# A change to a kernel

A Trainium2 kernel in raw Bass. Each change is traced through the code before it is run; then its result is given, and at the end why.

## The inputs

From the reference program:

~~~python
D_MODEL = 2048
BATCH = 1
SEQ = 256
DEPTH = 1
MIX_WIDTH = D_MODEL
DIFF_WIDTH = MIX_WIDTH // 2
MLA_WIDTH = MIX_WIDTH - DIFF_WIDTH
DH_DIFF = 64
DV_DIFF = 2 * DH_DIFF
H_DIFF = DIFF_WIDTH // DV_DIFF
QK_NOPE = 128
QK_ROPE = 64
QK_HEAD = QK_NOPE + QK_ROPE
V_MLA = 128
H_MLA = MLA_WIDTH // V_MLA
Q_LORA = 512
KV_LORA = 256
ROPE_THETA = 10000.0
D_FF = ((8 * D_MODEL + 3 * 256 - 1) // (3 * 256)) * 256
REL_BUCKETS = 32
REL_MAX_DIST = 128
Q_BLOCK = 128
EPS = 1e-6
Q_DIFF_COLS = H_DIFF * 2 * DH_DIFF
K_DIFF_COLS = H_DIFF * 2 * DH_DIFF
V_DIFF_COLS = H_DIFF * DV_DIFF
IN_COLS = Q_DIFF_COLS + K_DIFF_COLS + V_DIFF_COLS + Q_LORA + KV_LORA + QK_ROPE
N_MEM = 256
BRANCH_W = 1024
N_BRANCH = 3
CHUNK = 128
SG_GROUPS = 8
SG_GROUP_W = BRANCH_W // SG_GROUPS
SSM_GROUP_W = 16
SSM_GROUPS = BRANCH_W // SSM_GROUP_W
SSM_STATE = 64
XA_HEADS = 4
XA_HEAD_DIM = BRANCH_W // XA_HEADS
N_IN = 7 * BRANCH_W + N_BRANCH * D_MODEL
DT_MIN = 1e-3
DT_MAX = 1e-1
EIG_CLIP = 1e-4
def setup_inputs(seed=0):
    out = dict(first_inputs(seed))
    for name, value in second_inputs(seed + 1).items():
        if name != "x":
            out[name + "_2"] = value
    return out
def setup_inputs(seed=0):
    import zlib
    import numpy as np
    out = dict(_drawn_inputs(seed))
    spreads = {}
    factors = {'g_norm1': 8.0,
     'g_q_diff': 8.0,
     'g_k_diff': 8.0,
     'lambda_vecs': 8.0,
     'g_subln': 23.774,
     'g_q_a': 8.0,
     'g_kv_a': 8.0,
     'g_q_mla': 8.0,
     'g_k_mla': 8.0,
     'g_norm2': 7.068,
     'mem_norm_g_2': 41.711,
     'sg_ln_g_2': 42.456,
     'sg_ln_b_2': 64.0,
     'ssm_a_re_2': 64.0,
     'ssm_a_im_2': 26.352,
     'ssm_log_dt_2': 27.616,
     'ssm_b_re_2': 35.032,
     'ssm_b_im_2': 37.008,
     'ssm_c_re_2': 36.416,
     'ssm_c_im_2': 37.72,
     'glu_w_2': 27.0,
     'glu_b_2': 64.0,
     'pre_norm_g_2': 4.963,
     'post_norm_g_2': 8.0,
     'sg_w_2': 2.723,
     'sg_b_2': 8.0,
     'ssm_d_2': 8.0}
    for name, (base, spread) in spreads.items():
        noise = np.random.default_rng([zlib.crc32(name.encode()), seed]).standard_normal(out[name].shape)
        drawn = base * np.exp(spread * noise) if base else spread * noise
        out[name] = __import__('jax').numpy.asarray(drawn.astype(out[name].dtype))
    for name, factor in factors.items():
        out[name] = (out[name] * factor).astype(out[name].dtype)
    return out
~~~

## The kernel

This version passes the check below. Parts that the changes do not touch are left out, as marked.

~~~python
from contextlib import ExitStack, contextmanager
import numpy as np
import concourse.bass as bass
from concourse import mybir
F32 = mybir.dt.float32
F32R = mybir.dt.float32r
ALU = mybir.AluOpType
ACT = mybir.ActivationFunctionType
AXX = mybir.AxisListType.X
P = 128
SEQ = 256
TT = SEQ // P
D = 2048
KD = D // P
W = 512
EPS = 1e-6
HD = 8
# ... lines 18 to 22 left out
RING = 4
AW = 2 * W
# ... lines 25 to 28 left out
TWO_PI = (6.28125, 1.9350051879882812e-03, 3.0199159819568e-07)
ROUND = 12582912.0
ROWS = {}
_at = 0
for _name, _n in (("c", 16), ("g_norm1", 16), ("g_norm2", 16), ("mem_g", 16), ("pre_g", 16),
                  ("g_q_a", 4), ("g_kv_a", 2), ("g_subln", 1), ("g_q_diff", 1), ("g_k_diff", 1),
                  ("g_q_mla", 1), ("g_k_mla", 1), ("sg_b", 8), ("ssm_d", 8)):
    ROWS[_name] = (_at, _n)
    _at += _n
NROWS = _at
WIDE_ROWS = {"c": "c", "g_norm1": "g_norm1", "g_norm2": "g_norm2", "mem_g": "mem_norm_g_2", "pre_g": "pre_norm_g_2"}
ROW_DMAS = len(ROWS) - len(WIDE_ROWS) + 2
SMALL_DMAS = 8
S0 = "gggg"
S1 = "gagagaga"
A4 = "aaaa"
A8 = "aaaaaaaa"
C_Q = ("gaga", "gaga", "gg")
IN_ORDER = (6, 7, 0, 1, 2, 3, 4, 5)
G8 = "gggggggg"
B2 = "bbg" * 8
# ... lines 50 to 56 stand in the diff
QUARTERS = 4
TAU = 64
PHASE_BLOCKS = SEQ // TAU
LEAD = 4
DOWN2 = 40
DOWN1_END = 32 + 64 + 10 + 32 + 6 * 16 + 4 * 12
XG_END, BR0_END, BR2_END, GLU_END, F_END, OUT_END = 112, 160, 208, 216, 264, 296
TILES = (["bx0", "bx1", "bx2", "bx3", "B0", "B1", "B2", "B3", "C0", "C1", "C2", "C3", "G0", "G1", "z0", "z1", "z2", "z3",
          "read0", "q0", "q1", "s0", "w0", "s1", "q2", "o0", "w1", "s2", "q3", "o1", "w2", "s3", "o2", "w3", "o3", "read1",
          "a0", "a1", "a2", "a3", "read2", "x0", "x1", "x2", "x3", "read3", "y00", "y01", "y10", "y11", "b0", "b1", "b2", "b3",
          "m0", "m1", "m2", "m3", "m4", "m5", "m6", "m7"])
TILE = {name: k for k, name in enumerate(TILES)}
LINKS = {('pool', 'diff'): 2}
def in_width(b):
    return W if b < 7 else IN1 - 7 * W
class Place:
    SERIES = ("raw", "ring", "fold", "unit", "block", "chunk", "ada", "head", "norm", "tanh", "high", "link")
    def __init__(self, engine, name, link):
        self.engine, self.name, self.sem = engine, name, link
        self.n = dict.fromkeys(self.SERIES, 0)
        self.i, self.per = None, {}
# ... lines 78 to 95 left out
    def loop(self, key, count, **per):
        if self.sem is not None:
            per["link"] = LINKS.get((self.name, key), 0)
        before = dict(self.n)
# ... lines 100 to 103 left out
        for s in self.SERIES:
            if s == "link" and self.n[s] - before[s] != per.get(s, 0):
                raise AssertionError(("LINK", self.name, key, self.n[s] - before[s]))
            assert self.n[s] - before[s] == per.get(s, 0), (self.name, key, s, self.n[s] - before[s])
            self.n[s] = before[s] + count * per.get(s, 0)
def build(nc, t, out):
    ctx = ExitStack()
    with ctx:
        def sb(name, shape, dt=F32, stack=ctx):
            return stack.enter_context(nc.sbuf_tensor(name, shape, dt))
# ... lines 114 to 119 left out
        x_hi = sb("x_hi", [P, KD, SEQ], F32R)
        x_lo = sb("x_lo", [P, KD, SEQ], F32R)
# ... lines 122 to 133 left out
        mod_cols = sb("mod_cols", [P, 4, KD])
        comb = sb("comb", [P, 3, KD])
        c_act = sb("c_act", [P, 3, KD])
# ... lines 137 to 155 left out
        with ExitStack() as ph:
            x_tok = sb("x_tok", [P, TT, D], stack=ph)
            m_tok = sb("m_tok", [P, TT, D], stack=ph)
            ring = sb("ring", [P, RING, AW], stack=ph)
            k_tok = sb("k_tok", [P, TT, BW], stack=ph)
            junk0 = sb("junk0", [P, D], stack=ph)
            acc_b = sb("acc_b", [P, AW], stack=ph)
            b_rows = sb("b_rows", [96, P], stack=ph)
            v_rows = sb("v_rows", [NROWS, P], stack=ph)
            lv_rows = sb("lv_rows", [P, 4, 64], stack=ph)
            rb_rows = sb("rb_rows", [32, HD], stack=ph)
            rb_wide = sb("rb_wide", [32, P], stack=ph)
            onehot = sb("onehot", [32, W], stack=ph)
            rb_line = sb("rb_line", [P, W], stack=ph)
            sm = sb("ssm_rows", [32, 24, P], stack=ph)
            ldt = sb("ldt", [32, 2], stack=ph)
        with ExitStack() as ph:
            proj = sb("proj", [P, TT, IN1], stack=ph)
            qm = proj[:, :, 0:1536]
            kvm = proj[:, :, 1536:3584]
            kpe = proj[:, :, 3840:3904]
# ... lines 177 to 183 stand in the diff
            q_pe = sb("q_pe", [P, TT, HD, 64], stack=ph)
            sb("beside_folds", [P, 640], stack=ph)
            c_lo = sb("c_lo", [P, 6, SEQ], F32R, stack=ph)
            with ExitStack() as q:
                squares = sb("squares", [P, 2, D], stack=q)
            bias_t = sb("bias_t", [P, HD, TT, SEQ], stack=ph)
        scaled_mla = lg[:, :, 1, 0:2 * P].rearrange("p s (a n) -> p s a n", a=TT)
        with ExitStack() as ph:
            x1 = sb("x1", [P, TT, D], stack=ph)
            xn = sb("xn", [P, TT, D], stack=ph)
# ... lines 194 to 200 stand in the diff
            y_x = y_ax[:, 2048:4096].rearrange("p (a n) -> p a n", a=TT)
            x1_back = y_ax[:, :].rearrange("p (a n) -> p a n", a=TT)
            uT = sb("uT", [P, 8, SEQ], stack=ph)
            cT = sb("cT", [P, 2, 8, P], stack=ph)
            sgT = sb("sgT", [P, 8, P], stack=ph)
            glu_row = sgT[:, :, :].rearrange("p a b -> p (a b)")
            with ExitStack() as q:
                bT = sb("bT", [P, 2, 8, P], stack=q)
                phase = sb("phase", [P, 2, 2, 8, TAU], stack=q)
            m_lo = sb("m_lo", [P, KD, SEQ], F32R, stack=ph)
            decay = sb("decay", [P, 2, 8, TAU], stack=ph)
            gel = sb("gel", [P, 2, SEQ], stack=ph)
            with ExitStack() as q:
                prep = sb("prep", [P, 8 * BW], stack=q)
            with ExitStack() as q:
                q_T = sb("q_T", [P, 2, W], stack=q)
                x_w = sb("x_w", [P, 2, W], stack=q)
                x_wT = sb("x_wT", [P, 2, W], stack=q)
            with ExitStack() as q:
                yo_hi = sb("yo_hi", [P, 8, SEQ], F32R, stack=q)
                yo_lo = sb("yo_lo", [P, 8, SEQ], F32R, stack=q)
            out_t = sb("out_t", [P, TT, D], stack=ph)
            with ExitStack() as q:
                yb_hi = sb("yb_hi", [P, 8, SEQ], F32R, stack=q)
                yb_lo = sb("yb_lo", [P, 8, SEQ], F32R, stack=q)
            with ExitStack() as q:
                m_hi = sb("m_hi", [P, KD, SEQ], F32R, stack=q)
            st = sb("st", [P, 2 * D], stack=ph)
            states = st[:, :].rearrange("p (b r j t) -> p b r j t", b=PHASE_BLOCKS, r=2, t=TAU)
        ln_rows = gate_row[:, :].rearrange("p (k n) -> p k n", k=2)
        prep_t = [prep[:, k * 512:(k + 1) * 512].rearrange("p (j h) -> p j h", h=16) for k in range(2)]
        prep_b = [prep[:, 6 * BW + k * 512:6 * BW + (k + 1) * 512].rearrange("p (j h) -> p j h", h=16) for k in range(2)]
        prep_c = [prep[:, 7 * BW + k * 512:7 * BW + (k + 1) * 512].rearrange("p (f n) -> p f n", n=64) for k in range(2)]
        wide_b = [prep[:, (2 + k) * BW:(3 + k) * BW] for k in range(2)]
# ... lines 235 to 241 stand in the diff
        x1_dram = nc.dram_tensor("x1_kept", (P, TT * D), F32, kind="Internal").ap()
        landed = [sem(f"landed{i}") for i in range(SLOTS)]
        ring_landed = [sem(f"ring_landed{i}") for i in range(RING)]
        ring_used = sem("ring_used")
        raw_used, hi_ready, units_multiplied = sem("raw_used"), sem("hi_ready"), sem("units_multiplied")
        pair_taken = [sem("pair0_taken"), sem("pair1_taken")]
        tile_full, tile_high = sem("tile_full"), sem("tile_high")
        tile_free = [sem("tile0_free"), sem("tile1_free")]
        chunks_turned, chunks_high, chunks_taken = sem("chunks_turned"), sem("chunks_high"), sem("chunks_taken")
        ada_summed, ada_taken = sem("ada_summed"), sem("ada_taken")
        norm_asked, norm_given = sem("norm_asked"), sem("norm_given")
        tanh_ready, tanh_used = sem("tanh_ready"), sem("tanh_used")
        act_link, dve_link, pool_link = sem("act_link"), sem("dve_link"), sem("pool_link")
        c_in, wide_rows_in = sem("c_in"), sem("wide_rows_in")
        rows_in, mem_in, x_in, small_in, gate_b_in = (sem(n) for n in ("rows_in", "mem_in", "x_in", "small_in", "gate_b_in"))
        consts_set, c_tanh = sem("consts_set"), sem("c_tanh")
        mem_scaled, x_scaled, comb_set = sem("mem_scaled"), sem("x_scaled"), sem("comb_set")
        line_summed, line_set, line_out, bias_in = (sem(n) for n in ("line_summed", "line_set", "line_out", "bias_in"))
        heads_spread = sem("heads_spread")
        lam_dots, lam_exp = sem("lam_dots"), sem("lam_exp")
# ... lines 262 to 265 left out
        head_out, head_scaled, head_oT, head_high, head_done = (sem("head_" + n) for n in ("out", "scaled", "oT", "high", "done"))
# ... lines 267 to 279 left out
            sem(n) for n in ("merged_set", "post_in", "x1_back_in", "out_squared", "out_set", "stored"))
        def rows_view(w):
            return w.rearrange("(k p) n -> p k n", p=P)
        def tok_view(x):
            return x.rearrange("(a p) n -> p a n", p=P)
        def pair(p):
            return psum[:, 2 * p:2 * p + 2, :]
        block = ctx.enter_context(nc.Block())
        @block.sync
        def _(sp):
            pl = Place(sp, "sp", None)
            views = {n: rows_view(t[n]) for n in (
                "w_ada", "w_in", "w_q_b", "w_kv_b", "w_out", "w_gate", "w_up", "w_down", "xa_wk", "xa_wv",
                "w_in_2", "glu_w", "w_branch", "w_out_2")}
            def walk(name, k, c, width=W):
                while True:
                    yield name, k, c, width
                    k += 2
            def load(seg, src=None):
                for kind in seg:
                    k, c = pl.n["fold"] % KD, pl.n["fold"] // KD * AW
# ... lines 301 to 307 stand in the diff
                    s = pl.slot("raw", SLOTS)
                    sp.wait_ge(raw_used, pl.at("raw", 1))
                    if kind == "a":
                        sp.dma_start(raw[:, s, :, :].rearrange("p a n -> p (a n)"),
                                     views["w_ada"][:, k, c:c + AW]).then_inc(landed[s], 16)
                        pl.step("fold")
                    else:
                        name, k, c, width = next(src)
                        sp.dma_start(raw[:, s, :, 0:width], views[name][:, k:k + 2, bass.ds(c, width)]).then_inc(landed[s], 16)
                    pl.step("raw")
            def first_weights():
                for name, c in (("xa_wk", 0), ("xa_wv", 0), ("xa_wk", W), ("xa_wv", W)):
                    for k in range(0, KD, 2):
                        yield name, k, c, W
                for b in IN_ORDER:
                    for k in range(0, KD, 2):
                        yield "w_in", k, b * W, in_width(b)
            ahead = first_weights()
            load("bbbbgggg", ahead)
            load("b" * KD)
            for m in range(3):
                load(B2, ahead)
            load(G8 + N0, ahead)
            for b in range(1, 6):
                load(B7, ahead)
            load("gbgbgb" + "g" * 9, ahead)
            load(A4)
            for b in range(3):
                load(C_Q[b], walk("w_q_b", 0, b * W, W))
            for b in range(4):
                load("g", walk("w_kv_b", 0, b * W, W))
# ... lines 339 to 347 stand in the diff
                load(S1 + S1, walk("w_gate", 0, b * W, W))
                load(S0 + S0, walk("w_up", 0, b * W, W))
            with pl.loop("ffn", 2, raw=16) as i:
                load(S0 + S0, walk("w_gate", 0, (i + 4) * W, W))
                load(S0 + S0, walk("w_up", 0, (i + 4) * W, W))
            with pl.loop("down", 2, raw=24) as i:
                load("g" * 12, walk("w_down", 0, i * 2 * W, W))
                load("g" * 12, walk("w_down", 0, i * 2 * W + W, W))
            with pl.loop("ffn2", 5, raw=16) as i:
                load(S0 + S0, walk("w_gate", 0, (i + 6) * W, W))
                load(S0 + S0, walk("w_up", 0, (i + 6) * W, W))
            with pl.loop("down2", 2, raw=20) as i:
                load("g" * 10, walk("w_down", 24, i * 2 * W, W))
                load("g" * 10, walk("w_down", 24, i * 2 * W + W, W))
            for part in (3, 1, 0, 2, 5, 4, 6):
                for b in range(2):
                    load(S0 + S0, walk("w_in_2", 0, part * BW + b * W, W))
            for b in range(4):
                load(S0 + S0, walk("w_in_2", 0, 7 * BW + b * W, W))
                load(S0, walk("w_branch", 0, b * W, W))
            with pl.loop("branch2", 4, raw=12) as i:
                load(S0 + S0, walk("w_in_2", 0, i * W + (7 * BW + 2 * D), W))
                load(S0, walk("w_branch", 16, i * W, W))
            for b in range(2):
                load(S0, walk("glu_w", 0, b * W, W))
            with pl.loop("branch1", 4, raw=12) as i:
                load(S0 + S0, walk("w_in_2", 0, i * W + (7 * BW + D), W))
                load(S0, walk("w_branch", 8, i * W, W))
            with pl.loop("w_out_2", 2, raw=16) as i:
                load(S0 + S0, walk("w_out_2", 0, i * 2 * W, W))
                load(S0 + S0, walk("w_out_2", 0, i * 2 * W + W, W))
            for a in range(TT):
                for h in range(2):
                    sp.wait_ge(out_set, 2 * a + h + 1)
                    sp.dma_start(tok_view(out)[:, a, h * BW:(h + 1) * BW], out_t[:, a, h * BW:(h + 1) * BW]).then_inc(stored, 16)
            sp.wait_ge(stored, 16 * 2 * TT)
        @block.tensor
        def _(pe):
# ... lines 386 to 388 left out
            pe.sem_inc(ring_used, RING)
# ... lines 390 to 393 left out
            pe.sem_inc(head_done, 2)
            pe.sem_inc(tanh_used, 1)
            def turn(srcs, rows=P):
                bank = 4 + pl.slot("chunk", 2)
                pe.wait_ge(chunks_taken, pl.at("chunk", 1))
                for j, src in enumerate(srcs):
                    r = src.shape[0]
                    last = pe.transpose(psum[0:src.shape[1], bank, j * P:j * P + r], src, ident[0:r, 0:r])
# ... lines 402 to 415 left out
            def multiply(seg):
                for kind in seg:
                    if kind != "g":
                        pl.step("fold")
                        pl.step("ring" if kind == "b" else "raw")
                        continue
                    pl.step("raw")
                    b, u, units, width = pl.slot("block", 2), state["u"], state["units"], state["width"]
                    if u == 0:
                        pe.wait_ge(pair_taken[b], pl.at("block", 0) // 2 + 1 if pl.i is None else taken_value(b))
                    pe.wait_ge(raw_used, pl.at("raw", SLOTS))
                    s = pl.slot("unit", SLOTS)
                    for a in range(TT):
                        for kk in range(2):
                            k = state["tile"] + 2 * u + kk
                            cut = slice(a * P, (a + 1) * P)
                            for n, (x, w) in enumerate(((state["hi"], w_hi), (state["lo"], w_hi), (state["hi"], w_lo))):
                                last = pe.matmul(pair(b)[:, a, 0:width], x[:, k, cut], w[:, s, kk, 0:width],
                                                 start=(u == 0 and kk == 0 and n == 0),
                                                 stop=(u == units - 1 and kk == 1 and n == 2))
                    last.then_inc(units_multiplied, 1)
                    pl.step("unit")
                    state["u"] += 1
                    if state["u"] == units:
                        pl.step("block")
            def taken_value(b):
                return pl.i * (pl.per["block"] // 2) + (pl.n["block"] // 2 + 1)
            def sum_ada():
                g = pl.n["ada"]
                if g < BY_RING:
                    pe.wait_ge(ring_used, RING + KD * (g + 1))
                elif g in RING_AGAIN:
                    pe.wait_ge(ring_used, RING + KD * (g + 1 - RING_AGAIN[0] + BY_RING))
# ... lines 449 to 460 left out
            def turn_and_multiply(x, kinds, ready=None, between=None):
                before = pl.n["chunk"]
                operand_ready()
                pe.wait_ge(ada_taken, pl.at("ada", 1))
                def turn_chunk(u):
                    if u >= 4:
                        pe.wait_ge(chunks_taken, 2 + before + u - 3)
# ... lines 468 to 480 left out
                for u in range(8):
                    pe.wait_ge(chunks_taken, 2 + before + u + 1)
                    multiply(kinds[u] if isinstance(kinds, list) else kinds)
# ... lines 484 to 486 left out
            turn([v_rows[0:KD, :]])
# ... lines 488 to 494 left out
            multiply("b" * KD)
            pe.wait_ge(mem_scaled, 2)
            turn_all(m_tok, KD)
            sum_ada()
            operand_ready()
            for m in range(3):
                begin(x_hi, x_lo, 0, 8)
                multiply(B2)
                sum_ada()
            begin(x_hi, x_lo, 0, 8)
            multiply(G8[:4])
            pe.wait_ge(x_scaled, 2)
            turn_and_multiply(x_tok, ["gb"] * 6 + ["g"] * 2, between=lambda: multiply(G8[4:]))
# ... lines 508 to 519 left out
            for n in range(1, 8):
# ... lines 521 to 524 left out
                if n == 1:
                    turn_steps()
                    for k in range(0, 8, 2):
                        multiply(seg[2 * k:2 * k + 4])
                        turn([k_tok[:, a, (k + j) * P:(k + j + 1) * P] for j in range(2) for a in range(TT)])
                    continue
                multiply(seg[:8])
                if n == 4:
                    turn_latent(4, 2)
                multiply(seg[8:])
# ... lines 535 to 557 left out
            multiply(G8[:3])
            turn_first()
            multiply(G8[:2])
            score_first()
            multiply(G8[:3])
# ... lines 563 to 569 left out
            def weigh(s, wT, value, h, bank):
                pe.wait_ge(head_wT_taken, h)
                pe.wait_ge(head_done, h)
# ... lines 573 to 607 left out
            def first_latent():
                begin(c_hi, c_lo, 0, 2)
                multiply(C_Q[0])
            multiply(A4)
# ... lines 612 to 627 left out
            pe.wait_ge(head_done, pl.at("head", 0))
            for b in range(1, 3):
                begin(c_hi, c_lo, 0, 2)
                multiply(C_Q[b])
            for b in range(4):
                begin(c_hi, c_lo, 4, 1)
                multiply("g")
# ... lines 635 to 645 left out
                for s in range(2):
                    pe.wait_ge(head_taken, pl.at("head", ahead + s + 1))
                    if ahead:
                        pe.wait_ge(head_exp, pl.at("head", ahead + s - 1))
                for a in range(TT):
                    to = [psum[:, 4 * s + 2, a * SEQ:(a + 1) * SEQ] for s in range(2)]
                    for s in range(2):
                        part = slice(64 * s, 64 * s + 64)
                        pe.matmul(to[s], turned[part, 0, a * P:(a + 1) * P], turned[part, 0, SEQ:2 * SEQ], start=True, stop=False)
                    for s in range(2):
                        last = pe.matmul(to[s], stT[:, s, 0, a * P:(a + 1) * P], stT[:, s, 0, SEQ:2 * SEQ], start=False, stop=True)
                        if a:
                            last.then_inc(head_scored, 1)
            def weigh_mla(i):
                for s in range(2):
                    turn_weights(s, lg[:, s, 0, :], head_exp, pl.at("head", s + 1))
                for s in range(2):
                    weigh(s, stT[:, s, 1, :], lambda kt: kvm[:, kt, i * 512 + s * 256 + P:i * 512 + (s + 1) * 256],
                          pl.at("head", s + 1), 4 * s + 1)
            def turn_out_mla():
                for s in range(2):
# ... lines 667 to 673 stand in the diff
            score_mla(0)
            turn_mla(2)
            score_mla(2)
            for i in range(HD // 2):
                weigh_mla(i)
                if i < HD // 2 - 2:
                    turn_mla(4)
                elif i == HD // 2 - 1:
                    first_out()
                turn_out_mla()
                if i < HD // 2 - 2:
                    score_mla(4)
                pl.step("head", 2)
            multiply("gg")
            sum_ada()
            multiply("ggg")
            pe.wait_ge(head_done, pl.at("head", 0))
            multiply(D_FIRST[7:])
            for b in range(1, 4):
                begin(x_hi, x_lo, 0, 8)
                multiply(D_LATE if b == 2 else D_EVEN)
                if b % 2:
                    sum_ada()
            def turn_hidden(n):
                pe.wait_ge(hidden_set, n)
                turn_all(hid, 4)
            def ffn_body(seg, n=None, last=False):
                begin(x_hi, x_lo, 0, 8)
                multiply(seg)
                multiply(seg)
# ... lines 704 to 708 left out
                multiply(S0 + S0)
            turn_and_multiply(xn, "ga", lambda u: pe.wait_ge(xn_set, 2 if u < 2 else 4))
            begin(x_hi, x_lo, 0, 8)
            multiply(S0 + S0)
# ... lines 713 to 717 left out
            multiply("gg")
            turn_hidden(6)
            multiply(G8)
            operand_ready()
            multiply("gg")
            for b in range(1, 4):
                begin(f_hi, f_lo, 0, 12)
                multiply("g" * 12)
# ... lines 726 to 729 left out
            first = pl.n["unit"] + DOWN2
# ... lines 731 to 735 left out
            def turned_tile(name, srcs):
                to = tile(name)
                for j, src in enumerate(srcs):
                    last = pe.transpose(to[:, j * P:(j + 1) * P], src, ident[:, :])
# ... lines 740 to 742 left out
            def up_to(u):
                while pl.n["unit"] - first < u:
                    at = pl.n["unit"] - first
# ... lines 746 to 763 left out
                    multiply("g")
# ... lines 765 to 961 left out
        def _(act):
# ... lines 963 to 979 left out
            def high(hi, scales=None, shifts=None, bank=None):
# ... lines 981 to 986 left out
                if scales is None:
                    src = psum[:, bank, :]
                else:
# ... lines 990 to 993 left out
                    src = turned[:, c, :]
                act.activation(hi, src.rearrange("p (k t) -> p k t", t=SEQ), ACT.Copy).then_inc(chunks_high, 1)
# ... lines 996 to 999 left out
            def high_and_split(hi, kinds, scale=None, shift=None):
                for k in range(0, KD, 2):
# ... lines 1002 to 1021 left out
            def mean_square(x, junk, slot):
# ... lines 1023 to 1026 left out
                last.then_inc(norm_asked, 1)
                pl.step("norm")
            act.wait_ge(chunks_taken, 2 + 1)
            act.activation(c_act[:, 0, :], col("c", 0, KD), ACT.Tanh, scale=0.5).then_inc(c_tanh, 1)
# ... lines 1031 to 1040 left out
            high_all(x_hi, KD, lambda k: col("mem_g", k))
            act.wait_ge(x_in, 16)
            act.wait_ge(norm_asked, 1)
# ... lines 1044 to 1065 left out
            for k in range(0, KD, 2):
# ... lines 1067 to 1081 left out
            def square_latent():
                for slot, lo, hi in ((3, 3072, 3584), (4, 3584, 3840)):
                    for a in range(TT):
                        last = act.activation(squares[:, a, 0:hi - lo], proj[:, a, lo:hi], ACT.Square, accum_out=stats[:, slot, a:a + 1])
                    last.then_inc(norm_asked, 1)
                    act.wait_ge(norm_asked, pl.at("norm", 1))
# ... lines 1088 to 1090 left out
            def high_latent(k):
                high(c_hi[:, k:k + 2, :], [col("g_q_a", k + j) if k < 4 else col("g_kv_a", k - 4 + j) for j in range(2)])
# ... lines 1093 to 1112 left out
            for n in range(1, 8):
# ... lines 1114 to 1123 left out
                if n == 6:
                    evicted()
                    square_heads(0)
                    split("gg", width)
                    square_heads(1)
                    split("gg", width)
                    continue
                if n == 7:
                    split("gg", width)
                    begin_diff(0)
                    split("gg", width)
# ... lines 1135 to 1142 left out
            def square_out():
                for s in range(2):
                    take_weights(s, stT[:, s, 1, :], pl.at("head", s + 1))
                for s in range(2):
# ... lines 1147 to 1150 left out
                    last.then_inc(norm_asked, 1)
# ... lines 1152 to 1171 left out
            act.wait_ge(head_done, pl.at("head", 2))
# ... lines 1173 to 1218 left out
                    act.wait_ge(head_oT, pl.at("head", s + 1))
                    act.activation(x_hi[:, i * 2 + 8 + s:i * 2 + 9 + s, :], psum[:, 4 * s + 1, 256:512].unsqueeze(1),
                                   ACT.Copy).then_inc(head_high, 1)
            begin_mla(0)
            begin_mla(2)
            weights_mla(0)
            for i in range(HD // 2 - 1):
                take_weights_mla()
                weights_mla(2)
                high_mla(i)
                if i < HD // 2 - 2:
                    begin_mla(4)
                pl.step("head", 2)
            split(A8 + S0)
            take_weights_mla()
            high_mla(HD // 2 - 1)
            pl.step("head", 2)
            def square_block(b, done, to):
                act.wait_ge(x1_block, done)
                for a in range(TT):
# ... lines 1239 to 1245 stand in the diff
                if b:
                    square_block(b - 1, b, spare)
                split("g" * seg[8:].count("g"))
            pl.step("block", 4)
            square_block(3, 4, spare)
            pl.step("norm")
            all_multiplied()
            high_and_split(x_hi, "ga", lambda k: comb[:, 1, k:k + 1], lambda k: mod_cols[:, 2, k:k + 1])
            def high_hidden(at):
                for k in range(2):
                    high(f_hi[:, bass.ds(at + 2 * k, 2), :])
            def ffn_body(seg, at=None):
                split(seg + seg + S0)
                if at is not None:
                    high_hidden(at)
                    act.wait_ge(chunks_turned, pl.at("chunk", 0))
                tanh_out(hid[:, :, :], 4)
                split(S0)
            split(S0)
            tanh_out(hid[:, :, :], 4)
# ... lines 1266 to 1273 left out
            split(S0 + "gg")
# ... lines 1275 to 1283 left out
            first = pl.n["unit"] + DOWN2
            def up_to(u):
                split("g" * (first + u + LEAD - pl.n["unit"]))
# ... lines 1287 to 1352 left out
            hidden = [hid[:, a, :] for a in range(TT)]
# ... lines 1354 to 1452 left out
            act.wait_ge(units_multiplied, first + BR0_END + SLOTS)
# ... lines 1454 to 1476 left out
            act.wait_ge(units_multiplied, first + BR2_END + SLOTS)
# ... lines 1478 to 1480 left out
            act.wait_ge(units_multiplied, first + GLU_END + SLOTS)
# ... lines 1482 to 1491 left out
            for b in range(4):
                split("g" * max(0, first + min(F_END + 8 * b + 8 + LEAD, OUT_END) - pl.n["unit"]))
                p = pl.slot("block", 2)
                act.wait_ge(units_multiplied, first + F_END + 8 * b + 8 + SLOTS)
                for a in range(TT):
                    last = act.activation(gel[:, :, :], pair(p)[:, a, :].rearrange("p (k t) -> p k t", k=2), ACT.Square,
                                          accum_out=part_sums[:, a, b:b + 1])
                    pl.link(last)
                act.sem_inc(out_squared, 1)
                pl.step("block")
        @block.vector
        def _(dve):
            pl = Place(dve, "dve", dve_link)
            link = pl.link
            def work(seg, width=W):
                for kind in seg:
                    r = pl.slot("raw", SLOTS)
                    if kind == "g":
                        s = pl.slot("unit", SLOTS)
                        dve.wait_ge(hi_ready, pl.at("unit", 1))
                        dve.tensor_tensor(w_lo[:, s, :, 0:width], raw[:, r, :, 0:width], w_hi[:, s, :, 0:width].bitcast(F32),
                                          ALU.subtract).then_inc(raw_used, 1)
                        pl.step("unit")
                    else:
                        g, k = pl.n["fold"] // KD, pl.n["fold"] % KD
# ... lines 1517 to 1526 stand in the diff
                            dve.wait_ge(raw_used, pl.at("raw", SLOTS))
                            before = g
                        if k:
                            last = dve.scalar_tensor_tensor(to, src, c, to, ALU.mult, ALU.add)
                        else:
                            if before > 0:
                                dve.wait_ge(ada_summed, before)
                            last = dve.tensor_scalar(to, src, c, None, ALU.mult)
                        pl.step("fold")
                        if kind == "b":
                            last.then_inc(ring_used, 1)
                            pl.step("ring")
                            continue
                        last.then_inc(raw_used, 1)
                    pl.step("raw")
            def take_ada(g):
                dve.wait_ge(ada_summed, g + 1)
                if g // 2 in (2, 5):
                    c = g % 2 * AW
                    row = gate_row[:, c:c + AW].rearrange("p (a n) -> p a n", a=2)
# ... lines 1547 to 1550 left out
            def low(hi, lo, from_turned=False, bank=None):
                c = pl.slot("chunk", 2)
                src = turned[:, c, :] if from_turned else psum[:, 4 + c, :]
                dve.wait_ge(chunks_high, pl.at("high", 1))
                dve.tensor_tensor(lo, src.rearrange("p (k t) -> p k t", t=SEQ), hi.bitcast(F32), ALU.subtract).then_inc(chunks_taken, 1)
# ... lines 1556 to 1560 left out
            def low_and_work(kinds, from_turned=False):
                for k in range(0, KD, 2):
# ... lines 1563 to 1571 left out
            plain([(col("c", 0, KD), 0, KD)])
            dve.wait_ge(c_tanh, 1)
            dve.wait_ge(chunks_taken, pl.at("chunk", 2))
            link(dve.scalar_tensor_tensor(c_act[:, 1, :], c_act[:, 0, :], 1.0, col("c", 0, KD), ALU.add, ALU.mult))
            link(dve.tensor_scalar(c_act[:, 2, :], c_act[:, 1, :], 0.5, None, ALU.mult))
            work("bbbb")
            plain([(b_cols[:, :], 0, 96), (cols[:, KD:], P + KD, NROWS - KD)])
# ... lines 1579 to 1588 left out
            for k in range(0, KD, 2):
# ... lines 1590 to 1608 left out
            dve.scalar_tensor_tensor(comb[:, 0, :], mod_cols[:, 1, :], 1.0, col("g_norm1", 0, KD), ALU.add, ALU.mult).then_inc(comb_set, 1)
# ... lines 1610 to 1646 left out
            for k in range(0, KD, 2):
# ... lines 1648 to 1657 left out
            def sum_heads(a):
                dve.wait_ge(qk_squared, a + 1)
                last = dve.tensor_reduce(head_stats[:, a * 32:a * 32 + 32], squares[:, a, :].rearrange("p (g n) -> p g n", n=64), AXX, ALU.add)
                if a == 1:
                    last.then_inc(norm_asked, HD // 2)
            heads_given = pl.n["norm"] + 2
            qk_scale = head_stats[:, :].rearrange("p (a g) -> p a g", a=TT)
            def stage_diff(i, s, ahead=0):
# ... lines 1666 to 1668 left out
                for n in range(2):
                    h = 2 * (i + ahead) + s
                    src = proj[:, :, 1024 * n + P * h:1024 * n + P * (h + 1)].rearrange("p a (c d) -> p a c d", c=2)
                    by = qk_scale[:, :, 16 * n + 2 * h:16 * n + 2 * h + 2].unsqueeze(3).to_broadcast([P, TT, 2, 64])
                    last = dve.tensor_tensor(staged[:, s, 2 * n:2 * n + 2, :].rearrange("p a (c d) -> p a c d", c=2), src, by, ALU.mult)
                last.then_inc(head_staged, 1)
            def scores_diff(i, ahead, heads=(0, 1)):
                for s in heads:
# ... lines 1677 to 1681 left out
                    bias = bias_t[:, h:h + 1, :, :].rearrange("p h a k -> p h (a k)").to_broadcast([P, 2, W])
# ... lines 1683 to 1685 left out
            for n in range(1, 8):
# ... lines 1687 to 1701 left out
                if n == 7:
                    sum_heads(0)
                    work("gg")
                    sum_heads(1)
                    take_ada(6)
                    work("gg")
                    stage_diff(0, 0)
                    stage_diff(0, 1)
                    work("gg")
# ... lines 1711 to 1724 left out
                if n == 4:
                    low_all(c_hi[:, 0:4, :], c_lo[:, 0:4, :], 4, True)
# ... lines 1727 to 1729 left out
                if n == 4:
                    low_all(c_hi[:, 4:6, :], c_lo[:, 4:6, :], 2, True)
            pl.step("block", 8)
            def take_out(s, h, from_turned, dst, src):
                dve.wait_ge(head_high, h)
                dve.tensor_tensor(dst, src.unsqueeze(1), from_turned, ALU.subtract).then_inc(head_done, 1)
# ... lines 1736 to 1793 left out
            def stats_of(first, half):
                return head_stats[:, first:first + 16].rearrange("p (a h) -> p a h", a=TT)[:, :, 4 * half:4 * half + 4]
            def sum_q(half):
# ... lines 1797 to 1800 left out
                last.then_inc(norm_asked, 1)
# ... lines 1802 to 1805 left out
            def sum_k(half):
# ... lines 1807 to 1813 left out
                last.then_inc(norm_asked, 1)
# ... lines 1815 to 1867 left out
                    for a in range(TT):
                        last = dve.tensor_scalar(scaled_mla[:, s, a, :], psum[:, 4 * s + 1, a * P:(a + 1) * P], small[:, s, k + a:k + a + 1],
                                                 None, ALU.mult)
                    last.then_inc(head_scaled, 1)
            def end_mla(i):
                for s in range(2):
                    h = slice(i * 2 + 8 + s, i * 2 + 9 + s)
                    take_out(s, pl.at("head", s + 1), x_hi[:, h, :].bitcast(F32), x_lo[:, h, :], psum[:, 4 * s + 1, 256:512])
            stage_mla(0, 0)
            stage_mla(0, 2)
            max_mla(0)
            late_heads()
            sums_mla(0)
            for i in range(HD // 2 - 1):
                if i == 0:
                    dve.wait_ge(norm_given, pl.at("norm", 2))
                    pl.step("norm", 2)
                if i < HD // 2 - 2:
                    stage_mla(i, 4)
                max_mla(2)
                scale_mla()
# ... lines 1889 to 1898 stand in the diff
                p = pl.slot("block", 2)
                cut = slice(b * W, (b + 1) * W)
                dve.wait_ge(units_multiplied, pl.at("unit", SLOTS - beyond))
                gate = gate_row[:, cut].unsqueeze(1).to_broadcast([P, TT, W])
                dve.tensor_tensor(xn[:, :, cut], pair(p), gate, ALU.mult).then_inc(pair_taken[p], 1)
                pl.step("block")
                dve.wait_ge(pair_taken[p], (pl.n["block"] + 1 - p) // 2 + 1)
                link(dve.tensor_tensor(x1[:, :, cut], x1[:, :, cut], xn[:, :, cut], ALU.add))
                if signal:
                    dve.sem_inc(x1_block, 1)
            for b in range(4):
                seg = D_FIRST if b == 0 else D_LATE if b == 2 else D_EVEN
                work(seg[4 if b == 0 else 0:8])
                if b == 1:
                    dve.wait_ge(x1_in, 16)
                if b > 0:
                    add_gated(b - 1, seg[:8].count("g"))
                work(seg[8:])
                if b == 2:
                    take_ada(8)
            add_gated(3, 0)
            take_ada(9)
            dve.wait_ge(ada_taken, 1 + 10)
            link(dve.scalar_tensor_tensor(comb[:, 1, :], mod_cols[:, 3, :], 1.0, col("g_norm2", 0, KD), ALU.add, ALU.mult))
            dve.sem_inc(x1_set, 1)
            def sum_parts(slot, sem, count):
                dve.wait_ge(sem, count)
                dve.tensor_reduce(stats[:, slot, 0:TT], part_sums[:, :, :], AXX, ALU.add).then_inc(norm_asked, 1)
# ... lines 1927 to 1937 left out
            def gate_hidden():
                p = pl.slot("block", 2)
                dve.wait_ge(tanh_ready, pl.at("tanh", 1))
                dve.scalar_tensor_tensor(hid[:, :, :], hid[:, :, :], 1.0, pair(p), ALU.add, ALU.mult).then_inc(pair_taken[p], 1)
                pl.step("block")
            def up_hidden(beyond):
# ... lines 1944 to 1946 left out
                dve.scalar_tensor_tensor(hid[:, :, :], hid[:, :, :], 0.5, pair(p), ALU.mult, ALU.mult).then_inc(pair_taken[p], 1)
# ... lines 1948 to 1976 left out
            work("gg")
            low_hidden(20)
            work("gg" + S0)
# ... lines 1980 to 1990 left out
            first = pl.n["unit"] + DOWN2
            def up_to(u):
                work("g" * (first + u + LEAD - pl.n["unit"]))
# ... lines 1994 to 2162 left out
            last.then_inc(norm_asked, 1)
# ... lines 2164 to 2391 left out
            for b in range(4):
                work("g" * max(0, first + min(F_END + 8 * b + 8 + LEAD, OUT_END) - pl.n["unit"]))
# ... lines 2394 to 2411 left out
        def _(pool):
# ... lines 2413 to 2417 left out
            for name, (at, n) in ROWS.items():
                if name in WIDE_ROWS:
                    continue
                src = t[lines.get(name, name)]
                if name in ("g_q_diff", "g_k_diff"):
                    for j in range(2):
                        pool.dma_start(v_rows[at:at + 1, j * 64:j * 64 + 64], src.unsqueeze(0)).then_inc(rows_in, 16)
                else:
                    pool.dma_start(v_rows[at:at + n, :], src[0:n * P].rearrange("(k n) -> k n", n=P)).then_inc(rows_in, 16)
# ... lines 2427 to 2435 left out
            def inverse_root(slot, width, count, at=0):
                pool.wait_ge(norm_asked, pl.at("norm", 1))
# ... lines 2438 to 2457 left out
            pool.wait_ge(norm_asked, pl.at("norm", 1))
            for a in range(TT):
                pool.dma_start(bias_t[:, :, a, :],
# ... lines 2461 to 2467 left out
            with pl.loop("diff", HD // 2, norm=2) as i:
                for s in range(2):
                    pool.wait_ge(norm_asked, pl.at("norm", 1))
# ... lines 2471 to 2474 left out
            def half_root(first, half):
                pool.wait_ge(norm_asked, pl.at("norm", 1))
                v = head_stats[:, first:first + 16].rearrange("p (a h) -> p a h", a=TT)[:, :, 4 * half:4 * half + 4]
# ... lines 2478 to 2483 left out
            pool.wait_ge(head_done, 2 + 16)
# ... lines 2485 to 2519 left out
            def phases(k):
                b, cut = k % 2, slice(8 * k, 8 * k + 8)
                if k >= 2:
                    pool.wait_ge(phases_used, k - 1)
                    spare = bT[:, :, 0:2, :].rearrange("p r f n -> p r (f n)")
                else:
                    spare = prep[:, 0:512].rearrange("p (r n) -> p r n", r=2)
# ... lines 2527 to 2531 left out
                while n < TAU:
                    old, new = e[:, :, :, 0:n], e[:, :, :, n:2 * n]
                    cos, sin = (e[:, i:i + 1, :, n - 1:n].to_broadcast([P, 2, 8, n]) for i in range(2))
                    tmp = spare[:, :, 0:8 * n].rearrange("p r (j t) -> p r j t", t=n)
# ... lines 2536 to 2599 left out
~~~

## The check

Each version is built for the chip and then run in the instruction-level simulator with its race detector on. The run must end, and the outputs must be finite and agree with the reference within bounds. A version can fail by a data race, a semaphore race, a deadlock, NaN or inf, wrong values, a read of memory that it has not written, or a refusal by the build. The simulator fills memory that was never written with NaN and refuses most reads of bytes that still belong to an earlier tile.

## Change 1, to the kernel above

~~~diff
--- before.py
+++ after.py
@@ -50,7 +50,10 @@
 B7 = "gbgbgbgbgbgbgbg"
 N0 = "gbgbgbgbgbgbgg"
 D_EVEN = "gbgbgbgbgbgbgbgb"
-D_FIRST = "ggggggggbbbbbbbb"
+D_FIRST = "gggggggg"
+EARLY = "bbbbbbbb"
+EARLY_LOADS = "bbbbgbgbgbgb"
+QUERY_ASKS = 19
 D_LATE = "ggggbbgbbgbbgbbg"
 RING_AGAIN = (8, 9)
 BY_RING = 7
@@ -177,7 +180,9 @@
             staged = sb("staged", [P, 2, 6, P], stack=ph)
             stT = sb("stT", [P, 2, 2, W], stack=ph)
             lg = sb("lg", [P, 2, 2, W], stack=ph)
-            c_hi = sb("c_hi", [P, 6, SEQ], F32R, stack=ph)
+            with ExitStack() as q:
+                c_hi = sb("c_hi", [P, 6, SEQ], F32R, stack=q)
+            acc_c = sb("acc_c", [P, 6 * SEQ], stack=ph)
             k_pe = sb("k_pe", [P, TT, 64], stack=ph)
             pe_gain = sb("pe_gain", [P, 2, 64], stack=ph)
             rtmp = sb("rtmp", [P, TT, HD, 32], stack=ph)
@@ -194,7 +199,6 @@
             hid = sb("hid", [P, TT, W], stack=ph)
             f_hi = sb("f_hi", [P, 24, SEQ], F32R, stack=ph)
             f_lo = sb("f_lo", [P, 24, SEQ], F32R, stack=ph)
-            x1_spare = sb("x1_spare", [P, TT, W], stack=ph)
         with ExitStack() as ph:
             y_ax = sb("y_ax", [P, 4096], stack=ph)
             y_a = y_ax[:, 0:2048].rearrange("p (a n) -> p a n", a=TT)
@@ -235,7 +239,12 @@
         wide_c = [prep[:, (4 + k) * BW:(5 + k) * BW] for k in range(2)]
         sgw = prep[:, BW:2 * BW].rearrange("p (g n) -> p g n", n=P)
         acc_a = acc[:, :, :].rearrange("p a n -> p (a n)")
+        late_ring = bias_t[:, :, :, :].rearrange("p (s h) a n -> p s (h a n)", s=RING)
+        def ring_of(g):
+            return ring if g < BY_RING else late_ring
         def sums_of(g):
+            if g == RING_AGAIN[0]:
+                return acc_c[:, 0:AW]
             return acc_b[:, :] if g < BY_RING and g % 2 == 0 else acc_a
         psum = ctx.enter_context(nc.psum_tensor("psum", [P, 8, W], F32))
         line_dram = nc.dram_tensor("rel_line", (HD, P, W), F32, kind="Internal").ap()
@@ -301,7 +310,7 @@
                     if kind == "b":
                         s = pl.slot("ring", RING)
                         sp.wait_ge(ring_used, pl.at("ring", 1))
-                        sp.dma_start(ring[:, s, :], views["w_ada"][:, k, c:c + AW]).then_inc(ring_landed[s], 16)
+                        sp.dma_start(ring_of(pl.n["fold"] // KD)[:, s, :], views["w_ada"][:, k, c:c + AW]).then_inc(ring_landed[s], 16)
                         pl.step("ring")
                         pl.step("fold")
                         continue
@@ -339,9 +348,10 @@
             load(A8)
             for b in range(4):
                 if b == 0:
-                    load(D_FIRST[:8], walk("w_out", 0, 0, W))
-                    sp.wait_ge(head_done, 2 + 16)
-                    load(D_FIRST[8:])
+                    first = walk("w_out", 0, 0, W)
+                    sp.wait_ge(norm_asked, QUERY_ASKS)
+                    load(EARLY_LOADS, first)
+                    load(D_FIRST[4:], first)
                     continue
                 load(D_LATE if b == 2 else D_EVEN, walk("w_out", 0, b * W, W))
             for b in range(4):
@@ -667,7 +677,7 @@
                     turn_out(s, scaled_mla[:, s, :, :], pl.at("head", s + 1), 4 * s + 1)
             def first_out():
                 pe.wait_ge(head_exp, pl.at("head", 2))
-                multiply(A8)
+                multiply(A8 + EARLY)
                 begin(x_hi, x_lo, 0, 8)
                 multiply("gg")
             turn_mla(0)
@@ -1239,7 +1249,7 @@
                     last = act.activation(to[a], x1[:, a, b * W:(b + 1) * W], ACT.Square, accum_out=part_sums[:, a, b:b + 1])
                 pl.link(last)
                 act.sem_inc(x1_squared, 1)
-            spare = [x1_spare[:, a, :] for a in range(TT)]
+            spare = [hid[:, a, :] for a in range(TT)]
             for b in range(4):
                 seg = D_FIRST if b == 0 else D_LATE if b == 2 else D_EVEN
                 split("g" * (seg[:8].count("g") - (4 if b == 0 else 0)))
@@ -1517,10 +1527,10 @@
                         to, c = sums_of(g), c_act[:, 2, k:k + 1]
                         if kind == "b":
                             s = pl.slot("ring", RING)
-                            src = ring[:, s, :]
+                            src = ring_of(g)[:, s, :]
                             dve.wait_ge(ring_landed[s], 16 * (pl.n["ring"] // RING + 1))
                             dve.wait_ge(ring_used, pl.at("ring", RING))
-                            before = g - 1 if g < BY_RING else g
+                            before = g - 1 if g < BY_RING or g == RING_AGAIN[1] else 0
                         else:
                             src = raw[:, r, :, :].rearrange("p a n -> p (a n)")
                             dve.wait_ge(landed[r], pl.landed())
@@ -1889,10 +1899,11 @@
                 sums_mla(2)
                 end_mla(i)
                 pl.step("head", 2)
-            work("gg")
+            work("gg" + EARLY[0:3])
             scale_mla()
-            work("gg")
+            work("gg" + EARLY[3:5])
             end_mla(HD // 2 - 1)
+            work(EARLY[5:8])
             pl.step("head", 2)
             take_ada(7)
             def add_gated(b, beyond, signal=True):
~~~

### Trace

1. Hunks in order.
- Constants: `D_FIRST` becomes eight g; `EARLY` is eight b; `EARLY_LOADS` is b b b b g b g b g b g b; `QUERY_ASKS` is 19.
- `acc_c` takes the bytes of `c_hi`, whose stack closes first.
- `x1_spare` is removed.
- `late_ring` is a view of `bias_t`; `ring_of(g)` picks it for g of 7 and up; `sums_of(8)` becomes `acc_c`.
- The SP ring DMA writes through `ring_of`.
- SP replaces eight g loads, a wait on `head_done` and the b loads with a wait on `norm_asked`, `EARLY_LOADS`, and four g.
- PE's `first_out` steps over `A8 + EARLY`.
- ACT's junk for the x1 squares becomes `hid`.
- DVE reads through `ring_of`, with a new `before`.
- DVE folds `EARLY` as 3, 2 and 3 around `scale_mla` and `end_mla`.

2. `acc_c` bytes. Summing the printed allocations from the phase's start: `proj` 31232, `staged` to 37376, `stT` to 45568, `lg` to 53760, so `c_hi` and `acc_c` are both 53760 to 59904. `acc_c[:, 0:AW]` needs 4096 of its 6144 bytes. Can g = 8 be written while PE still reads `c_hi`? PE issues the `C_Q` and w_kv_b matmuls before `score_mla`, and the Trainium skill (TensorE page) says matmuls complete in program order. DVE's first fold of g = 8 follows the MLA heads, which depend on those scores. In the next phase the same bytes fall inside `f_hi` (36864 to 61440), which is filled only in the feed-forward part, after PE's `sum_ada` in block 1. This closes on the order of PE and DVE work.

3. `late_ring` bytes. `k_pe`, `pe_gain`, `rtmp`, `q_pe`, `beside_folds` and `c_lo` bring `bias_t` to 75776 to 92160. Its view is 4 slots of 2·2·256 = 1024 fp32, which equals `AW`. The old `x1_spare` at 86016 to 90112 would have overlapped it, so its removal fits. `squares` also has these bytes. Is every reader finished at `norm_asked` 19? `sum_q`, `sum_k` and `late_heads` have their deciding lines left out, so the exact meaning of 19 cannot be checked here.

4. `hid` as junk lies at 32768 to 36864, over `staged`. `square_block` waits on `x1_block`, which DVE raises after `add_gated(0)`; that call waited for the w_out units, which PE issues after the MLA transposes. The later `tanh_out(hid...)` is on the same engine, with `pl.link(last)` between. No hazard is visible.

5. New `before`. At g = 8 it is 0, so there is no wait; `acc_c` has no earlier sum. At g = 9 it is 8, so `ada_summed` >= 8, meaning g = 7 has been summed out of `acc_a`. Correct for both.

6. Ring counts. Loads of kind b before this place: 4 + 16 + 3·16 + 6 + 5·7 + 3 = 112, or seven groups of 16. Then the new text has 8 + 8 + 8 + 8 = 32 for g = 8 and 9. PE's target for g = 8 is 4 + 16·8 = 132 = 4 + 112 + 16, and for g = 9 it is 148. The totals agree.

7. Raw counts for block 0 of w_out. SP loads 4 g in `EARLY_LOADS` and 4 in `D_FIRST[4:]`. ACT splits `S0` (4), then 8 − 4. DVE does "gg", "gg" and `seg[4:8]`. PE does 2 + 2 + 3 + 1. All come to 8, so DVE's first "gg" is exactly g1 and g2 of this block and not older units.

8. Order on SP, with numbers. `sp.wait_ge(ring_used, pl.at("ring", 1))` asks for n + 1; PE gave `RING` = 4 at the start, and DVE adds 1 per fold. DVE's own `pl.at("ring", RING)`, meaning that all its earlier folds are done, confirms the form n + extra. After 112 folds `ring_used` is 116.
- b1: n = 112, waits 113, passes.
- b2, b3, b4: wait 114, 115, 116, pass.
- g1: a raw slot, issued.
- b5: n = 116, waits 117. Slot 0 must first be released by DVE's fold of b1.
- g2, b6, g3, b7, g4, b8 stand behind this wait in SP's stream.

9. Order on DVE. `work("gg" + EARLY[0:3])` runs g1, g2, b1, b2, b3. Can DVE reach b1 without g2? In the g branch it executes `dve.wait_ge(hi_ready, pl.at("unit", 1))` before the subtraction. `hi_ready` for g2 comes from ACT's `split(A8 + S0)`, which cannot produce the high part of a unit whose DMA has not been issued. DVE takes its stream in order, so b1 is not folded until g2 has been.

10. Closing the cycle. SP holds at b5 for `ring_used` 117; only DVE's fold of b1 can give it, since PE's `multiply` merely steps its counters for kind b. DVE holds at g2 for `hi_ready`; ACT holds for g2's data; g2's DMA is behind b5 on SP. Could more ring room break it? `RING` is 4 and `late_ring` has `s=RING`, so this version has no more. Could b1 be folded in an earlier DVE call? Step 6 puts exactly 112 folds before, and `EARLY` is split 3 + 2 + 3 only after the head loop. The old text loaded all eight g before any b, so DVE's "gg" did not depend on ring space.

11. The wait on 19 itself. Asks up to that point depend on the query and key blocks, loaded before it. No load after the wait visibly feeds them, so SP can pass it; the blocking point is b5.

12. Weighing. The overlays in `acc_c` and `hid` hold on the printed lines; the reuse of `bias_t` rests partly on unseen ones. The cycle of steps 8 to 10 needs no particular timing: five ring loads are put before the second g, while DVE demands two g before its first b and the ring has four slots. PE then waits for g2 as well, and the run cannot end. The forecast is a deadlock at the start of w_out's first block.

Verdict before the run: it deadlocks (chance of passing: 4 in 100).

### Result

The version deadlocked.

~~~text
DeadlockException: Deadlock detected!
simulate(): machine quiescent with 6 timeline(s) still parked — deadlock:
  Core 0: SP waits for DVE, DVE waits for ACT, ACT waits for SP.
  The program has branches, so an instruction said to be still to come may never run.
  Core 0: SP is stuck at I-532 (DMACopy, kernel.py:313): ring_used (Sem108) is 116 and must be >= 117. DVE I-16023 (TensorScalarPtr, kernel.py:1544) would add 1, but comes 2 instructions after I-16020, where DVE is stuck; 31 more instructions would add to it.
  Core 0: DVE is stuck at I-16020 (TensorTensor, kernel.py:1522): hi_ready (Sem110) is 107 and must be >= 108. ACT I-12651 (Activation, kernel.py:987) would add 1, but comes 1 instruction after I-12650, where ACT is stuck; 526 more instructions would add to it.
  Core 0: ACT is stuck at I-12650 (EventSemaphore, just before kernel.py:987): landed3 (Sem103) is 480 and must be >= 496. SP I-534 (DMACopy, kernel.py:325) would add 16, but comes 1 instruction after I-532, where SP is stuck; 102 more instructions would add to it.
  Core 0: PL is stuck at I-18587 (DMACopy, kernel.py:2496): head_done (Sem169) is 16 and must be >= 18. DVE I-16047 (TensorTensor, kernel.py:1745) would add 1, but comes 17 instructions after I-16020, where DVE is stuck; 1 more instruction would add to it.
  Core 0: PE is stuck at I-4146 (EventSemaphore, just before kernel.py:585): head_wT_taken (Sem164) is 14 and must be >= 15. ACT I-12659 (Activation, kernel.py:1105) would add 1, but comes 6 instructions after I-12650, where ACT is stuck; 1 more instruction would add to it.
~~~

## Trying a fix

Steps 8 to 10 found this: SP's `ring_used` 116 of 117 is b5, DVE's `hi_ready` 107 of 108 is g2's subtraction, and ACT's `landed3` 480 of 496 is g2's load. A repair must issue g2 before b5, which only the order in `EARLY_LOADS` decides.

~~~diff
--- before.py
+++ after.py
@@ -53,5 +53,5 @@
 D_FIRST = "gggggggg"
 EARLY = "bbbbbbbb"
-EARLY_LOADS = "bbbbgbgbgbgb"
+EARLY_LOADS = "bbbbggbgbgbb"
 QUERY_ASKS = 19
 D_LATE = "ggggbbgbbgbbgbbg"
~~~

g1 and g2 now precede b5. g3 and g4 wait only for folds of b1 and b2, so ACT can finish `S0` before the weights that `scale_mla` needs; b7 and b8 need b3 and b4. Totals stay eight b and four g. The risk is a race over the bytes of `bias_t` that the deadlock hid, since the meaning of 19 rests on left-out lines; the four ring loads already issued drew no complaint. Chance of passing: 77 in 100.

The patched version passed the check.

The pass confirms that issuing g2 ahead of b5 ends the deadlock, and the simulator's race detector found no race behind it; the patch was not run on a chip. It cures the fault and keeps `EARLY`, with one alternation fewer. "A repair must issue g2 before b5" is false: DVE could fold b1 before it splits g2. "wait only for folds of b1 and b2" is also false: each g load waits for `raw_used`.

## Why change 1 failed

The rule comes from the code: each engine's stream is in order, and a ring of four slots lets SP issue four b loads before DVE has folded one. Before the change all eight g of w_out's first block were loaded ahead of every b of that block, so DVE's "gg" never depended on ring space. A chip would hang too (not run): the Trainium skill's page on debugging hangs lists an unsatisfiable set of semaphore waits as a cause.

The trace in hindsight. Steps 8 to 10 decided it. Step 6's 32 later folds also agree with the message: one, plus "31 more".

One remark in step 12 is imprecise: "PE then waits for g2 as well". PE depends on g2 only through ACT and is parked earlier, likely in `weigh`, at `head_wT_taken` 14 of 15. It is held directly by ACT's later work, before the "gg" of `first_out`.

Step 2's "DVE's first fold of g = 8 follows the MLA heads" is too broad. `EARLY[0:3]` is folded before `scale_mla()` and `end_mla(HD // 2 - 1)` of the last pair; it follows the last `max_mla(2)` and `sums_mla(2)`, which come after that pair's scores.

Step 3 left the meaning of `QUERY_ASKS = 19` open, because its lines are left out. SP did get past that wait to I-532, as step 11 expected, and the patched version keeps the value and passes in the simulator.

To carry over. When loads of two kinds are interleaved on one issuing queue, count, at each slot wait, how many of each kind the queue has issued by then, and check that this covers what the consumer takes, in its own order, before it frees the slot waited for.
